# A change to a kernel

A Trainium2 kernel in Tile for eight cores. Each change is traced through the code before it is run; then its result is given, and at the end why.

## The inputs

From the reference program:

~~~python
D_MODEL = 1024
BATCH = 1
SEQ = 256
DEPTH = 1
HEAD_DIM = 64
H_SB = 6
H_MOBA = 5
H_DSA = 5
W_SB = H_SB * HEAD_DIM
W_MOBA = H_MOBA * HEAD_DIM
W_DSA = H_DSA * HEAD_DIM
MOBA_BLOCK = 256
MOBA_TOPK = 3
MOBA_Q_CHUNK = 64
DSA_TOPK_MAX = 256
IDX_HEADS = 8
IDX_DIM = 64
Q_BLOCK = 128
D_FF = -(-8 * D_MODEL // (3 * 256)) * 256
N_BRANCH = 3
D_IN = 3 * W_SB + 3 * W_MOBA + 3 * W_DSA + IDX_HEADS * IDX_DIM + IDX_DIM + IDX_HEADS + N_BRANCH * D_MODEL
RMS_EPS = 1e-6
NEG_BIG = -1e30
ALIBI_HEADS = H_MOBA + H_DSA
kernel_name = "hybrid_sb_moba_dsa_adaln_sandwich"
_drawn_inputs = setup_float32
def setup_float32(seed: int = 0) -> dict:
    key = jax.random.key(0)
    ks = jax.random.split(key, 16)
    nrm = lambda k, shape, s: jax.random.normal(k, shape, jnp.float32) * s
    L, D = DEPTH, D_MODEL
    return {
        "x": nrm(ks[0], (BATCH, SEQ, D), 1.0),
        "c": nrm(ks[1], (BATCH, D), 1.0),
        "w_ada": nrm(ks[2], (L, D, 6 * D), 0.5 * D ** -0.5),
        "b_ada": nrm(ks[3], (L, 6 * D), 0.01),
        "g_pre_mix": 1.0 + nrm(ks[4], (L, D), 0.02),
        "g_post_mix": 1.0 + nrm(ks[5], (L, D), 0.02),
        "w_in": nrm(ks[6], (L, D, D_IN), D ** -0.5),
        "b_gate": nrm(ks[7], (L, N_BRANCH * D), 0.01),
        "w_proj_sb": nrm(ks[8], (L, W_SB, D), W_SB ** -0.5),
        "w_proj_moba": nrm(ks[9], (L, W_MOBA, D), W_MOBA ** -0.5),
        "w_proj_dsa": nrm(ks[10], (L, W_DSA, D), W_DSA ** -0.5),
        "w_o": nrm(ks[11], (L, D, D), D ** -0.5),
        "g_pre_ffn": 1.0 + nrm(ks[12], (L, D), 0.02),
        "g_post_ffn": 1.0 + nrm(ks[13], (L, D), 0.02),
        "w_up": nrm(ks[14], (L, D, 2 * D_FF), D ** -0.5),
        "w_down": nrm(ks[15], (L, D_FF, D), D_FF ** -0.5),
    }
def setup_float32(seed=0):
    import zlib
    import numpy as np
    out = dict(_drawn_inputs(seed))
    spreads = {}
    factors = {'b_ada': 2.875,
     'g_pre_mix': 2.873,
     'g_post_mix': 8.0,
     'b_gate': 21.505,
     'g_pre_ffn': 22.579,
     'g_post_ffn': 33.176}
    for name, (base, spread) in spreads.items():
        noise = np.random.default_rng([zlib.crc32(name.encode()), seed]).standard_normal(out[name].shape)
        drawn = base * np.exp(spread * noise) if base else spread * noise
        out[name] = __import__('jax').numpy.asarray(drawn.astype(out[name].dtype))
    for name, factor in factors.items():
        out[name] = (out[name] * factor).astype(out[name].dtype)
    return out
def setup_inputs():
    return {k: jnp.asarray(v).astype(jnp.bfloat16) for k, v in setup_float32(0).items()}
~~~

## The kernel

This version passes the check below.

~~~python
import numpy as np
from concourse import mybir
import concourse.bass as bass
A = mybir.AluOpType
F = mybir.ActivationFunctionType
X = mybir.AxisListType.X
BF = mybir.dt.bfloat16
F32 = mybir.dt.float32
G8 = [list(range(8))]
ALL = ("core_a", "core_b", "hbm")
NEG = -1e30
def input_shard_spec():
    return {
        "c": (None, ALL),
        "w_ada": (None, ALL, None),
        "w_proj_sb": (None, None, ALL),
        "w_proj_moba": (None, None, ALL),
        "w_proj_dsa": (None, None, ALL),
        "w_o": (None, ALL, None),
        "w_down": (None, ALL, None),
    }
def _consts():
    import ml_dtypes
    bf = ml_dtypes.bfloat16
    q = np.arange(256)[:, None]
    k = np.arange(256)[None, :]
    strict = np.where(k < q, 0.0, 1.0)
    causal = np.where(k <= q, 0.0, 1.0)
    sl = (2.0 ** (-8.0 * np.arange(1, 11) / 10)).astype(np.float32)
    per = np.zeros(16, np.float32)
    per[6:11] = sl[0::2]
    per[11:16] = sl[1::2]
    al = np.zeros((32, 768), np.float32)
    r = per.copy()
    for i in range(3):
        p = r.astype(bf).astype(np.float32)
        al[i, 0:512] = np.repeat(p, 32)
        r = r - p
    al[0:3, 512:768] = np.arange(256, dtype=np.float32)[None]
    rep = NEG * np.tile(np.eye(32, dtype=np.float32), (1, 4))
    shared = np.concatenate([al, rep], 1)
    return np.concatenate([strict, causal, np.tile(shared, (8, 1))], 1).astype(np.float32).astype(bf)
def kernel(tc, ins, outs):
    with tc.manual_schedule():
        _body(tc, ins, outs)
def _body(tc, ins, outs):
    nc = tc.nc
    V, S, T, P = nc.vector, nc.scalar, nc.tensor, nc.gpsimd
    consts_d = nc.inline_tensor(_consts(), name="constsc")
    w_in = ins["w_in"][0]
    SYNC = mybir.DependencyInfo(mybir.DependencyClass.Sync, mybir.DependencyReason.DATA)
    def after(inst, on):
        tc.add_manual_dep(inst.ins, on.ins.name, SYNC, reason="pace")
    with tc.sbuf_pool(name="sb", bufs=1) as sb, tc.psum_pool(name="ps", bufs=1) as psp:
        n = [0]
        def t(shape, dt=F32, name=None):
            n[0] += 1
            return sb.tile(shape, dt, name=name or f"t{n[0]}")
        B = [psp.tile([128, 512], F32, name=f"bank{i}") for i in range(8)]
        x = t([128, 2, 1024], BF, "x")
        cc_ = t([128, 1], BF, "cc_")
        wa = t([128, 2048], BF, "wa")
        xo = t([128, 256], BF, "xo")
        wixk = t([128, 8, 72], BF, "wixk")
        wixq = t([128, 8, 512], BF, "wixq")
        prmA = t([56, 128], BF, "prmA")
        prmB = t([27, 128], BF, "prmB")
        cst = t([32, 1408], BF, "cst")
        mk = cst[:, 0:512].rearrange("p (a k) -> p a k", a=2)
        alib = cst[0:3, 512:1280]
        rep = cst[:, 1280:1408]
        msel = t([32, 256], BF, "msel")
        wqkv = t([128, 8, 384], BF, "wqkv")
        wg = t([128, 8, 3, 128], BF, "wg")
        wp = t([128, 8, 128], BF, "wp")
        wo = t([128, 1024], BF, "wo")
        wa2 = t([128, 4096], BF, "wa2")
        wup = t([128, 8, 2, 352], BF, "wup")
        wd = t([128, 3, 1024], BF, "wd")
        wz = t([128, 512], BF, "wz")
        idf = t([128, 128], F32, "idf")
        idb = t([128, 128], BF, "idb")
        onesf = t([128, 256], F32, "onesf")
        eps = t([128, 1], F32, "eps")
        G4 = t([128, 128], F32, "G4")
        repT = t([128, 32], F32, "repT")
        modp = t([128, 16], F32, "modp")
        modall = t([128, 8, 16], F32, "modall")
        modp2 = [t([128, 16], F32, f"modp2{i}") for i in range(2)]
        modall2 = [t([128, 8, 16], F32, f"modall2{i}") for i in range(2)]
        kixo = t([128, 32], F32, "kixo")
        kix = t([128, 8, 32], F32, "kix")
        ko = t([128, 256], BF, "ko")
        kall = t([128, 8, 256], BF, "kall")
        vo = t([128, 256], BF, "vo")
        vall = t([128, 8, 256], BF, "vall")
        qs = t([128, 8, 2, 32], BF, "qs")
        qall = t([128, 8, 64], BF, "qall")
        oT = [t([128, 4, 32], BF, f"oT{i}") for i in range(2)]
        oall = [t([128, 4, 8, 32], BF, f"oall{i}") for i in range(2)]
        yp = [t([128, 8, 32, 4], BF, f"yp{i}") for i in range(2)]
        yr = [t([128, 8, 128], BF, f"yr{i}") for i in range(2)]
        h2 = [t([128, 4, 32], BF, f"h2{i}") for i in range(2)]
        h2all = [t([128, 4, 8, 32], BF, f"h2all{i}") for i in range(2)]
        zp = [t([128, 8, 32, 4], BF, f"zp{i}") for i in range(2)]
        zr = [t([128, 8, 128], BF, f"zr{i}") for i in range(2)]
        fo = t([128, 256], BF, "fo")
        foall = t([128, 8, 256], BF, "foall")
        def load(out, in_, on=None):
            d = nc.sync.dma_start(out=out, in_=in_)
            if on is not None:
                after(d, on)
            return d
        xsrc = ins["x"][0].rearrange("(t p) d -> p t d", p=128)
        wqix = w_in[:, 3072:3584].rearrange("(k p) n -> p k n", p=128)
        load(x[:, 0, :], xsrc[:, 0, :])
        nc.scalar.dma_start(out=cc_[:], in_=ins["c"][0].rearrange("(p o) -> p o", o=1))
        load(x[:, 1, :], xsrc[:, 1, :])
        pid = nc.sync.partition_id()
        load(xo[:], ins["x"][0, bass.ds(pid * 32, 32), :].rearrange("r (a c) -> (r a) c", a=4))
        for i in range(2):
            nc.scalar.dma_start(out=wa[:, 1024 * i:1024 * i + 1024], in_=ins["w_ada"][0, :, 1024 * i:1024 * i + 1024])
        S.preload_act_table_set("natural_log_exp_and_others")
        load(prmA[0:48, :], ins["b_ada"][0].rearrange("(r p) -> r p", p=128))
        load(prmA[48:56, :], ins["g_pre_mix"][0].rearrange("(r p) -> r p", p=128))
        load(wixk[:], w_in[:, 3584:3656].rearrange("(k p) n -> p k n", p=128))
        load(wixq[:, 0:2, :], wqix[:, 0:2, :])
        V.memset(wz[:], 0.0)
        P.memset(eps[:], 1e-6)
        P.memset(idf[:], 1.0)
        P.affine_select(out=idf[:], in_=idf[:], pattern=[[1, 128]], compare_op=A.is_equal, fill=0.0, base=0, channel_multiplier=-1)
        P.tensor_copy(idb[:], idf[:])
        P.memset(G4[:], 1.0)
        g4 = G4[:].rearrange("p (g a) -> p g a", a=4)
        P.affine_select(out=g4, in_=g4, pattern=[[-4, 32], [0, 4]], compare_op=A.is_ge, fill=0.0, base=0, channel_multiplier=1)
        P.affine_select(out=g4, in_=g4, pattern=[[4, 32], [0, 4]], compare_op=A.is_ge, fill=0.0, base=3, channel_multiplier=-1)
        P.memset(onesf[:], 1.0)
        P.memset(qs[:], 0.0)
        def warm(k, b=7):
            for _ in range(k):
                T.matmul(B[b][:], wz[:, 0:128], wz[:], start=True, stop=True)
        with tc.collective(
            replica_groups=G8, sems=16,
            shared_outs=[modall[:], modall2[0][:], modall2[1][:], kix[:], kall[:], vall[:], qall[:], oall[0][:], oall[1][:], yr[0][:], yr[1][:], h2all[0][:], h2all[1][:], zr[0][:], zr[1][:], foall[:]],
        ) as cc:
            ns = [0]
            def send(*pairs, **kw):
                i = ns[0]
                ns[0] += 1
                inc = 0
                for dst, src, kw in pairs:
                    inc += cc.remote_dma_broadcast_einops(dst, src, remote_sem=cc.sems[i], **kw)
                cc.wait_inc(cc.sems[i], inc, acquire=[p[0] for p in pairs])
            AG2 = dict(repeat="R p f -> S p R f")
            AG3 = dict(repeat="R p c f -> S p c R f")
            A2A = dict(rearrange="R p S f -> S p R f")
            warm(9)
            e = t([128, 1])
            S.activation(e[:], cc_[:], F.Exp, scale=-1.0)
            ss = t([128, 2])
            ssb = t([128, 2])
            sq = t([128, 1024])
            sq2 = t([128, 1024])
            S.activation(sq[:], x[:, 0, :], F.Square, accum_out=ss[:, 0:1])
            S.activation(sq[:, 0:512], x[:, 1, 0:512], F.Square, accum_out=ssb[:, 0:1])
            V.tensor_scalar(out=e[:], in0=e[:], scalar1=1.0, scalar2=None, op0=A.add)
            V.reciprocal(e[:], e[:])
            ca = t([128, 1])
            V.tensor_tensor(out=ca[:], in0=e[:], in1=cc_[:], op=A.mult)
            chl = t([128, 2], BF)
            V.tensor_copy(chl[:, 0:1], ca[:])
            V.tensor_tensor(out=chl[:, 1:2], in0=ca[:], in1=chl[:, 0:1], op=A.subtract)
            V.scalar_tensor_tensor(out=sq2[:, 0:512], in0=x[:, 1, 512:1024], scalar=1.0, in1=x[:, 1, 512:1024], op0=A.mult, op1=A.mult, accum_out=ssb[:, 1:2])
            V.tensor_tensor(out=ss[:, 1:2], in0=ssb[:, 0:1], in1=ssb[:, 1:2], op=A.add)
            sso = t([128, 1])
            V.scalar_tensor_tensor(out=sq2[:, 512:768], in0=xo[:], scalar=1.0, in1=xo[:], op0=A.mult, op1=A.mult, accum_out=sso[:])
            rst = t([128, 2])
            S.activation(rst[:], ss[:], F.Ln, scale=1.0 / 1024, bias=eps[:])
            S.activation(rst[:], rst[:], F.Exp, scale=-0.5)
            D = t([128, 3, 2, 128], BF, "D")
            def diag_hi(i, r):
                S.activation(D[:, i, 0, :], idf[:], F.Copy, scale=r)
            def diag_lo(i, r):
                return V.scalar_tensor_tensor(out=D[:, i, 1, :], in0=idf[:], scalar=r, in1=D[:, i, 0, :], op0=A.mult, op1=A.subtract)
            diag_hi(1, rst[:, 1:2])
            pm = B[4]
            for j in range(16):
                T.matmul(pm[:, 2 * j:2 * j + 2], wa[:, 128 * j:128 * j + 128], chl[:], start=True, stop=True)
            T.matmul(B[5][:, 0:1], G4[:], sso[:], start=True, stop=True)
            warm(2)
            rso = t([128, 1])
            S.activation(rso[:], B[5][:, 0:1], F.Ln, scale=1.0 / 1024, bias=eps[:])
            S.activation(rso[:], rso[:], F.Exp, scale=-0.5)
            diag_hi(2, rso[:])
            modi = V.tensor_reduce(out=modp[:], in_=pm[:, 0:32].rearrange("p (j two) -> p j two", two=2), axis=X, op=A.add)
            V.tensor_scalar(out=D[:, 0, 0, :], in0=idb[:], scalar1=rst[:, 0:1], scalar2=None, op0=A.mult)
            send((modall[:], modp[:], AG2))
            lo0 = diag_lo(0, rst[:, 0:1])
            diag_lo(2, rso[:])
            diag_lo(1, rst[:, 1:2])
            V.tensor_reduce(out=repT[:], in_=idf[:].rearrange("p (m q) -> p q m", m=4), axis=X, op=A.add)
            load(wixq[:, 2:4, :], wqix[:, 2:4, :], lo0)
            load(wixq[:, 4:8, :], wqix[:, 4:8, :])
            load(prmB[24:27, :], ins["b_gate"][0].rearrange("(b r) -> b r", b=3)[:, bass.ds(pid * 128, 128)])
            for i, nm in enumerate(["g_post_mix", "g_pre_ffn", "g_post_ffn"]):
                load(prmB[8 * i:8 * i + 8, :], ins[nm][0].rearrange("(r p) -> r p", p=128))
            load(cst[:], consts_d[bass.ds(pid * 32, 32), :])
            def xt(tt, j0, j1):
                for j in range(j0, j1):
                    o = (j % 2) * 256 + tt * 128
                    for hl in range(2):
                        T.matmul(B[j // 2][:, o:o + 128], x[:, tt, 128 * j:128 * j + 128], D[:, tt, hl, :], start=(hl == 0), stop=(hl == 1))
            xt(0, 0, 8)
            prmT = t([128, 83], F32, "prmT")
            T.matmul(B[5][:, 128:184], prmA[:], idb[0:56, 0:56], start=True, stop=True)
            S.copy(prmT[:, 0:56], B[5][:, 128:184])
            for j in range(2):
                for hl in range(2):
                    T.matmul(B[6][:, 128 * j:128 * j + 128], xo[:, 128 * j:128 * j + 128], D[:, 2, hl, :], start=(hl == 0), stop=(hl == 1))
            xt(1, 0, 8)
            warm(3)
            m16 = t([128, 16], F32, "m16")
            V.tensor_reduce(out=m16[:], in_=modall[:].rearrange("p r f -> p f r"), axis=X, op=A.add)
            V.tensor_tensor(out=m16[:], in0=m16[:], in1=prmT[:, 0:16], op=A.add)
            a1 = t([128, 8], F32, "a1")
            V.scalar_tensor_tensor(out=a1[:], in0=m16[:, 8:16], scalar=1.0, in1=prmT[:, 48:56], op0=A.add, op1=A.mult)
            def ja(ap):
                return ap.rearrange("p (a j) -> p j a", j=2)
            ho = t([128, 8, 32], F32, "ho")
            V.tensor_tensor(out=ho[:].rearrange("p (j a) r -> p j r a", j=2), in0=B[6][:, 0:256].rearrange("p (j r a) -> p j r a", j=2, a=4), in1=ja(a1[:]).unsqueeze(2).broadcast_to([128, 2, 32, 4]), op=A.mult)
            V.tensor_tensor(out=ho[:].rearrange("p (j a) r -> p j a r", j=2), in0=ho[:].rearrange("p (j a) r -> p j a r", j=2), in1=ja(m16[:, 0:8]).unsqueeze(3).broadcast_to([128, 2, 4, 32]), op=A.add)
            hown = t([128, 8, 2, 32], BF, "hown")
            V.tensor_copy(hown[:, :, 0, :], ho[:])
            V.tensor_tensor(out=hown[:, :, 1, :], in0=ho[:], in1=hown[:, :, 0, :], op=A.subtract)
            hT = t([128, 8, 256], BF, "hT")
            def hchunk(j, eng):
                src = B[j // 2][:, (j % 2) * 256:(j % 2) * 256 + 256]
                if eng is S:
                    return S.activation(hT[:, j, :], src, F.Identity, scale=a1[:, j:j + 1], bias=m16[:, j:j + 1])
                return V.tensor_scalar(out=hT[:, j, :], in0=src, scalar1=a1[:, j:j + 1], scalar2=m16[:, j:j + 1], op0=A.mult, op1=A.add)
            for j in range(6):
                hch = hchunk(j, S)
            hchunk(6, V)
            korder = [2 * a + j for j in range(2) for a in range(4)]
            for i, k in enumerate(korder):
                for d in range(2):
                    T.matmul(B[4][64 * d:64 * d + 64, 0:64], wixk[:, k, 0:64], hown[:, i, :, :].rearrange("p a b -> p (a b)"), start=(i == 0), stop=(i == 7), tile_position=(0, 64 * d))
            kixi = V.tensor_reduce(out=kixo[:], in_=B[4][:, 0:64].rearrange("p (a b) -> p b a", a=2), axis=X, op=A.add)
            send((kix[:], kixo[:], AG2))
            hchunk(7, V)
            for i, k in enumerate(korder):
                for a in range(2):
                    T.matmul(B[5][0:32, 64:72], hown[:, i, a, :], wixk[:, k, 64:72], start=(i == 0 and a == 0), stop=(i == 7 and a == 1))
            w32 = t([32, 8], F32, "w32")
            S.copy(w32[:], B[5][0:32, 64:72])
            for m in range(4):
                for i, k in enumerate(korder):
                    T.matmul(B[6][:, 64 * m:64 + 64 * m], wixq[:, k, 128 * m:128 * m + 128], hown[:, i, :, :].rearrange("p a b -> p (a b)"), start=(i == 0), stop=(i == 7))
            qix = t([128, 4, 32], F32, "qix")
            V.tensor_reduce(out=qix[:], in_=B[6][:, 0:256].rearrange("p (m a b) -> p m b a", m=4, a=2), axis=X, op=A.add)
            for m in range(4):
                T.matmul(B[5][32 * m:32 * m + 32, 128:130], idf[0:32, 0:32], w32[:, 2 * m:2 * m + 2], start=True, stop=True, tile_position=(0, 32 * m))
            wv = t([128, 2], F32, "wv")
            S.copy(wv[:], B[5][:, 128:130])
            lw = t([128, 2, 32], F32, "lw")
            for par in range(2):
                V.tensor_scalar(out=lw[:, par, :], in0=repT[:], scalar1=wv[:, par:par + 1], scalar2=None, op0=A.mult)
            T.matmul(B[7][:, 0:27], prmB[:], idb[0:27, 0:27], start=True, stop=True)
            S.copy(prmT[:, 56:83], B[7][:, 0:27])
            for j in range(3):
                for i in range(2):
                    h = pid * 2 + i
                    ge6 = h >= 6
                    ge11 = h >= 11
                    base = h * 64 + ge6 * 768 + ge11 * 640
                    step = 384 - ge6 * 64
                    load(wqkv[:, :, j * 128 + i * 64: j * 128 + i * 64 + 64],
                         w_in[:, bass.ds(base + step * j, 64)].rearrange("(k p) n -> p k n", p=128), kixi if (i, j) == (0, 1) else None)
            wada2 = ins["w_ada"][0, :, 2048:6144]
            def load_wg(b, on=None):
                load(wg[:, :, b, :], w_in[:, bass.ds(pid * 128 + (3656 + 1024 * b), 128)].rearrange("(k p) n -> p k n", p=128), on)
            load_wg(0)
            load(wa2[:, 0:1024], wada2[:, 0:1024])
            kixf = kix[:].rearrange("p r f -> p (r f)")
            pl = [B[4][:, 0:256], B[5][:, 0:256]]
            for m in range(4):
                for par in range(2):
                    T.matmul(pl[par][32 * m:32 * m + 32, :], qix[64 * par:64 * par + 64, m, :], kixf[64 * par:64 * par + 64, :], start=True, stop=True, tile_position=(64 * par, 32 * m))
            warm(2)
            rl = t([128, 2, 256], F32, "rl")
            S.activation(rl[:, 0, :], pl[0], F.Relu)
            V.tensor_scalar(out=rl[:, 1, :], in0=pl[1], scalar1=0.0, scalar2=None, op0=A.max)
            for par in range(2):
                T.matmul(B[6][0:32, 0:256], lw[:, par, :], rl[:, par, :], start=(par == 0), stop=(par == 1))
            work = t([32, 256], F32, "work")
            V.scalar_tensor_tensor(out=work[:], in0=mk[:, 1, :], scalar=NEG, in1=B[6][0:32, 0:256], op0=A.mult, op1=A.add)
            m8 = t([32, 8], F32, "m8")
            def top_a():
                V.max(out=m8[:], in_=work[:])
            def top_b():
                return V.match_replace(out=work[:], in_to_replace=m8[:], in_values=work[:], imm_value=-3e38)
            for j in range(2):
                for k in range(8):
                    T.matmul(B[j][:, 0:256], wqkv[:, k, 128 * j:128 * j + 128], hT[:, k, :], start=(k == 0), stop=(k == 7))
            for tt in range(2):
                for k in range(8):
                    T.matmul(B[2][:, 128 * tt:128 * tt + 128], hT[:, k, 128 * tt:128 * tt + 128], wqkv[:, k, 256:384], start=(k == 0), stop=(k == 7))
            for i in range(2):
                S.activation(qs[64 * i:64 * i + 64, :, i, :], B[0][64 * i:64 * i + 64, 0:256].rearrange("p (s f) -> p s f", s=8), F.Copy, scale=0.125)
            S.copy(ko[:], B[1][:, 0:256])
            send((qall[:], qs[:].rearrange("p s i f -> p s (i f)"), A2A), (kall[:], ko[:], AG2))
            S.preload_act_table_set("softplus")
            vi = S.copy(vo[:], B[2][:, 0:256])
            send((vall[:], vo[:], AG2))
            for _ in range(6):
                top_a()
                top_b()
            kx = alib[:, 512:768]
            msk = [mk[:, 0, :], mk[:, 1, :], msel[:]]
            sc = [B[3][:, 0:256], B[4][:, 0:256], B[5][:, 0:256], B[6][:, 0:256]]
            def scores(t4):
                first = True
                if t4 > 0:
                    T.matmul(sc[t4], alib[:, 128 * t4:128 * t4 + 128], kx, start=True, stop=False)
                    first = False
                for j in range(4):
                    h = 4 * t4 + j
                    R, i = h // 2, h % 2
                    T.matmul(sc[t4][32 * j:32 * j + 32, :], qall[:, R, 32 * i:32 * i + 32], kall[:, R, :], start=first, stop=False, tile_position=(0, 32 * j))
            def masks(t4, parts):
                for j0, j1, m in parts:
                    T.matmul(sc[t4][32 * j0:32 * j1, :], rep[:, 32 * j0:32 * j1], msk[m], start=False, stop=True, tile_position=(0, 32 * j0))
            pt = [t([128, 256], BF, f"p{i}") for i in range(4)]
            PT = [t([128, 2, 128], BF, f"PT{i}") for i in range(4)]
            ptb = [B[0][:, 0:256], B[1][:, 0:256], B[0][:, 256:512], B[1][:, 256:512]]
            po = [B[2][:, 256:384], B[3][:, 256:384]]
            li = t([128, 4], F32, "li")
            nm = t([128, 4], F32, "nm")
            dg = t([128, 4, 128], BF, "dg")
            P.memset(li[0:64, 1:2], 1.0)
            def smax(t4, r0):
                V.tensor_reduce(out=nm[r0:128, t4:t4 + 1], in_=sc[t4][r0:128, :], axis=X, op=A.max, negate=True)
            def sexp(t4, r0):
                S.activation(pt[t4][r0:128, :], sc[t4][r0:128, :], F.Exp, bias=nm[r0:128, t4:t4 + 1], accum_out=li[r0:128, t4:t4 + 1])
            def sdiag(t4):
                V.reciprocal(li[:, t4:t4 + 1], li[:, t4:t4 + 1])
                V.tensor_scalar(out=dg[:, t4, :], in0=idb[:], scalar1=li[:, t4:t4 + 1], scalar2=None, op0=A.mult)
            def ptmm(t4):
                m = idb[:] if t4 == 0 else dg[:, t4, :]
                for kb in range(2):
                    T.matmul(ptb[t4][:, 128 * kb:128 * kb + 128], pt[t4][:, 128 * kb:128 * kb + 128], m, start=True, stop=True)
            def ptcopy(t4, eng):
                o = PT[t4][:].rearrange("p a b -> p (a b)")
                if eng is S:
                    S.copy(o, ptb[t4])
                else:
                    V.tensor_copy(o, ptb[t4])
            def pvmm(t4):
                for j in range(4):
                    h = 4 * t4 + j
                    R, i = h // 2, h % 2
                    for kb in range(2):
                        c0 = 128 * kb + 64 * i
                        T.matmul(po[t4 // 2][64 * i:64 * i + 64, 32 * (R % 4):32 * (R % 4) + 32], vall[:, R, c0:c0 + 64], PT[t4][:, kb, 32 * j:32 * j + 32], start=(kb == 0), stop=(kb == 1), tile_position=(0, 64 * i))
            hb = t([128, 3], F32, "hb")
            P.tensor_scalar(out=hb[:], in0=prmT[:, 80:83], scalar1=0.5, scalar2=None, op0=A.mult)
            gt = t([128, 3, 256], F32, "gt")
            pgs = [B[7][:, 0:256], B[1][:, 256:512], B[2][:, 0:256]]
            def gate(b):
                for k in range(8):
                    T.matmul(pgs[b], wg[:, k, b, :], hT[:, k, :], start=(k == 0), stop=(k == 7))
            def gtanh(b):
                S.activation(gt[:, b, :], pgs[b], F.Tanh, bias=hb[:, b:b + 1], scale=0.5)
            load_wg(1, vi)
            load_wg(2)
            load(wp[:, 0:3, :], ins["w_proj_sb"][0].rearrange("(k p) n -> p k n", p=128))
            load(wp[:, 3:5, :], ins["w_proj_moba"][0, 0:256].rearrange("(k p) n -> p k n", p=128))
            load(wp[0:64, 5, :], ins["w_proj_moba"][0, 256:320])
            load(wp[64:128, 5, :], ins["w_proj_dsa"][0, 0:64])
            load(wp[:, 6:8, :], ins["w_proj_dsa"][0, 64:320].rearrange("(k p) n -> p k n", p=128))
            load(wo[:], ins["w_o"][0])
            load(wa2[:, 1024:2048], wada2[:, 1024:2048])
            gate(0)
            scores(0)
            masks(0, [(0, 4, 0)])
            scores(1)
            masks(1, [(0, 2, 0), (2, 4, 1)])
            scores(2)
            scores(3)
            masks(2, [(0, 3, 1)])
            sp = [t([128, 256], F32, f"sp{i}") for i in range(2)]
            zc = [t([128, 256], F32, f"zc{i}") for i in range(2)]
            rc = [t([128, 256], F32, f"rc{i}") for i in range(2)]
            S.activation(sp[0][:], sc[0], F.Softplus)
            S.activation(sp[1][0:64, :], sc[1][0:64, :], F.Softplus)
            S.copy(zc[0][:], sc[0])
            S.copy(zc[1][0:64, :], sc[1][0:64, :])
            S.preload_act_table_set("exp_and_others")
            def scan(i, r1):
                V.tensor_tensor_scan(out=rc[i][0:r1, ::-1], data0=onesf[0:r1, :], data1=sp[i][0:r1, ::-1], initial=0.0, op0=A.mult, op1=A.add)
            def subz(i, r1):
                P.tensor_tensor(out=rc[i][0:r1, :], in0=zc[i][0:r1, :], in1=rc[i][0:r1, :], op=A.subtract)
            top_a()
            scan(0, 128)
            subz(0, 128)
            top_b()
            top_a()
            scan(1, 64)
            subz(1, 64)
            top_b()
            V.scalar_tensor_tensor(out=msel[:], in0=work[:], scalar=-2e38, in1=mk[:, 1, :], op0=A.is_gt, op1=A.max)
            smax(1, 64)
            gate(1)
            gtanh(0)
            S.activation(pt[0][:], rc[0][:], F.Exp)
            S.activation(pt[1][0:64, :], rc[1][0:64, :], F.Exp)
            ptmm(0)
            ptcopy(0, S)
            pvmm(0)
            gtanh(1)
            masks(2, [(3, 4, 2)])
            masks(3, [(0, 4, 2)])
            gate(2)
            sexp(1, 64)
            smax(2, 0)
            smax(3, 0)
            sexp(2, 0)
            sdiag(1)
            sexp(3, 0)
            sdiag(2)
            ptmm(1)
            ptcopy(1, S)
            ptmm(2)
            sdiag(3)
            ptcopy(2, S)
            pvmm(1)
            ptmm(3)
            pvmm(2)
            ptcopy(3, V)
            S.copy(oT[0][:].rearrange("p a b -> p (a b)"), po[0])
            send((oall[0][:], oT[0][:], AG3))
            pvmm(3)
            o2 = V.tensor_copy(oT[1][:].rearrange("p a b -> p (a b)"), po[1])
            send((oall[1][:], oT[1][:], AG3))
            gtanh(2)
            S.preload_act_table_set("natural_log_exp_and_others")
            def mod_part(bank, i):
                for j in range(16):
                    T.matmul(bank[:, 2 * j:2 * j + 2], wa2[:, 128 * (16 * i + j):128 * (16 * i + j) + 128], chl[:], start=True, stop=True)
                V.tensor_reduce(out=modp2[i][:], in_=bank[:, 0:32].rearrange("p (j two) -> p j two", two=2), axis=X, op=A.add)
                send((modall2[i][:], modp2[i][:], AG2))
            m32 = t([128, 32], F32, "m32")
            m32t = t([128, 4, 16], F32, "m32t")
            vec = t([128, 3, 8], F32, "vec")
            bc = t([128, 3, 2, 32, 4], F32, "bc")
            row = t([128, 3, 256], F32, "row")
            def mod_sum(i):
                a_ = modall2[i]
                m_ = m32[:, 16 * i:16 * i + 16]
                P.tensor_tensor(out=m32t[:], in0=a_[:, 0:4, :], in1=a_[:, 4:8, :], op=A.add)
                P.tensor_tensor(out=m32t[:, 0:2, :], in0=m32t[:, 0:2, :], in1=m32t[:, 2:4, :], op=A.add)
                P.tensor_tensor(out=m_, in0=m32t[:, 0, :], in1=m32t[:, 1, :], op=A.add)
                P.tensor_tensor(out=m_, in0=m_, in1=prmT[:, 16 + 16 * i:32 + 16 * i], op=A.add)
            def rowbc(v_):
                for j in range(2):
                    P.tensor_copy(bc[:, v_, j, :, :], ja(vec[:, v_, :])[:, j, :].unsqueeze(1).broadcast_to([128, 32, 4]))
            def rowvec(v_, bank, eng=S):
                for j in range(2):
                    T.matmul(bank[:, 128 * j:128 * j + 128], bc[:, v_, j, :, :].rearrange("p r a -> p (r a)"), idf[:], start=True, stop=True)
                if eng is S:
                    S.copy(row[:, v_, :], bank[:, 0:256])
                else:
                    V.tensor_copy(row[:, v_, :], bank[:, 0:256])
            mod_part(B[0], 0)
            mod_sum(0)
            P.tensor_tensor(out=vec[:, 0, :], in0=m32[:, 0:8], in1=prmT[:, 56:64], op=A.mult)
            rowbc(0)
            def load_up(g, kh, on=None):
                load(wup[:, 4 * kh:4 * kh + 4, g, :], ins["w_up"][0, 512 * kh:512 * kh + 512, bass.ds(pid * 352 + g * 2816, 352)].rearrange("(k p) n -> p k n", p=128), on)
            load(wa2[:, 2048:4096], wada2[:, 2048:4096], o2)
            load_up(0, 0)
            load_up(0, 1)
            groups = [
                [(0, 0, 128), (1, 0, 128), (2, 0, 128)],
                [(3, 0, 128), (4, 0, 128), (5, 0, 64)],
                [(5, 64, 128), (6, 0, 128), (7, 0, 128)],
            ]
            pb = [B[1][:, 0:256], B[5][:, 0:256], B[6][:, 0:256]]
            def proj(b, i):
                c, r0, r1 = groups[b][i]
                T.matmul(pb[b], wp[r0:r1, c, :], oall[c // 4][r0:r1, c % 4, :, :].rearrange("p r f -> p (r f)"), start=(i == 0), stop=(i == 2))
            mg = [t([128, 256], BF, f"mg{b}") for b in range(3)]
            mt = [t([128, 256], BF, f"mt{b}") for b in range(3)]
            for i in range(3):
                proj(0, i)
            V.scalar_tensor_tensor(out=mg[0][:], in0=gt[:, 0, :], scalar=1.0, in1=pb[0], op0=A.add, op1=A.mult)
            proj(1, 0)
            warm(1)
            proj(1, 1)
            proj(1, 2)
            for i in range(3):
                proj(2, i)
            V.scalar_tensor_tensor(out=mt[1][:], in0=gt[:, 1, :], scalar=1.0, in1=pb[1], op0=A.add, op1=A.mult)
            V.scalar_tensor_tensor(out=mt[2][:], in0=gt[:, 2, :], scalar=1.0, in1=pb[2], op0=A.add, op1=A.mult)
            V.tensor_tensor(out=mg[1][:], in0=mt[1][:], in1=mg[0][:], op=A.add)
            V.tensor_tensor(out=mg[2][:], in0=mt[2][:], in1=mg[1][:], op=A.add)
            def evac(src, dst, a, scale, eng):
                out = dst[:, :, :, a]
                in_ = src.rearrange("p (s r) -> p s r", s=8)
                if eng is S:
                    return S.activation(out, in_, F.Copy, scale=scale)
                return V.tensor_scalar(out=out, in0=in_, scalar1=scale, scalar2=None, op0=A.mult)
            warm(3)
            yb = [0, 2, 3, 4, 1, 5, 6, 7]
            for j in range(2):
                for a in range(4):
                    c = 2 * a + j
                    py = B[yb[4 * j + a]][:, 0:256]
                    T.matmul(py, wo[:, 128 * c:128 * c + 128], mg[2][:], start=True, stop=True)
                    ye = evac(py, yp[j], a, 0.5, S if a % 2 == 0 else V)
                send((yr[j][:], yp[j][:].rearrange("p s r a -> p s (r a)"), A2A))
            load_up(1, 0, ye)
            load_up(1, 1)
            rowvec(0, B[0])
            mod_part(B[2], 1)
            mod_sum(1)
            P.tensor_scalar(out=vec[:, 1, :], in0=m32[:, 16:24], scalar1=1.0, scalar2=None, op0=A.add)
            P.tensor_tensor(out=vec[:, 1, :], in0=vec[:, 1, :], in1=prmT[:, 64:72], op=A.mult)
            rowbc(1)
            P.tensor_tensor(out=vec[:, 2, :], in0=m32[:, 24:32], in1=prmT[:, 72:80], op=A.mult)
            rowbc(2)
            warm(3)
            scr = t([128, 256], F32, "scr")
            scr2 = t([128, 256], F32, "scr2")
            def rstd(cols, dst):
                for i, ap in enumerate(cols):
                    T.matmul(dst, G4[:], ap, start=(i == 0), stop=(i == len(cols) - 1))
                r = t([128, 1])
                S.activation(r[:], dst, F.Ln, scale=1.0 / 1024, bias=eps[:])
                S.activation(r[:], r[:], F.Exp, scale=-0.5)
                return r
            def normed_add(src, ys, gg, base, out, slot):
                q2 = t([128, 2])
                u = t([128, 256])
                for j in range(2):
                    y = ys[j][:, 0:128]
                    for R in range(8):
                        T.matmul(y, src[j][:, R, :], idb[:], start=(R == 0), stop=(R == 7))
                    S.activation(scr[:, 128 * j:128 * j + 128], y, F.Square, accum_out=q2[:, j:j + 1])
                    V.tensor_tensor(out=u[:, 128 * j:128 * j + 128], in0=y, in1=gg[:, 128 * j:128 * j + 128], op=A.mult)
                r = rstd([q2[:, 0:1], q2[:, 1:2]], slot)
                return V.scalar_tensor_tensor(out=out, in0=u[:], scalar=r[:], in1=base, op0=A.mult, op1=A.add)
            x1 = t([128, 256], F32, "x1")
            normed_add(yr, [B[3], B[4]], row[:, 0, :], xo[:], x1[:], B[1][:, 0:1])
            q2 = t([128, 2])
            S.activation(scr[:, 0:128], x1[:, 0:128], F.Square, accum_out=q2[:, 0:1])
            V.scalar_tensor_tensor(out=scr2[:, 0:128], in0=x1[:, 128:256], scalar=1.0, in1=x1[:, 128:256], op0=A.mult, op1=A.mult, accum_out=q2[:, 1:2])
            rowvec(1, B[0], V)
            r2 = rstd([q2[:, 0:1], q2[:, 1:2]], B[5][:, 4:5])
            warm(3)
            h2t = t([128, 256], BF, "h2t")
            for j in range(2):
                V.scalar_tensor_tensor(out=h2t[:, 128 * j:128 * j + 128], in0=x1[:, 128 * j:128 * j + 128], scalar=r2[:], in1=row[:, 1, 128 * j:128 * j + 128], op0=A.mult, op1=A.mult)
            S.preload_act_table_set("silu_and_others")
            for j in range(2):
                hp = B[5 + j][:, 256:384]
                T.matmul(hp, h2t[:, 128 * j:128 * j + 128], idb[:], start=True, stop=True)
                h2i = V.tensor_tensor(out=h2[j][:], in0=hp.rearrange("p (r a) -> p a r", a=4), in1=ja(m32[:, 8:16])[:, j, :].unsqueeze(2).broadcast_to([128, 4, 32]), op=A.add)
                send((h2all[j][:], h2[j][:], dict(repeat="R p a f -> S p a R f")))
            load(wd[:, 0:2, :], ins["w_down"][0, 0:256].rearrange("(k p) n -> p k n", p=128), h2i)
            load(wd[0:96, 2, :], ins["w_down"][0, 256:352])
            warm(4)
            at = t([128, 3, 256], BF, "at")
            th = t([128, 3, 256], F32, "th")
            ub = [[B[0][:, 0:256], B[1][:, 0:256]], [B[5][:, 0:256], B[6][:, 0:256]], [B[2][:, 0:256], B[3][:, 0:256]]]
            def up(j, m, g):
                M = 128 if m < 2 else 96
                for a in range(4):
                    T.matmul(ub[m][g][0:M, :], wup[:, 2 * a + j, g, 128 * m:128 * m + M], h2all[j][:, a, :, :].rearrange("p r f -> p (r f)"), start=(j == 0 and a == 0), stop=(j == 1 and a == 3))
            for m in range(3):
                for g in range(2):
                    up(0, m, g)
            for m in range(3):
                M = 128 if m < 2 else 96
                for g in range(2):
                    up(1, m, g)
                S.activation(th[0:M, m, :], ub[m][0][0:M, :], F.Silu)
                V.tensor_tensor(out=at[0:M, m, :], in0=ub[m][1][0:M, :], in1=th[0:M, m, :], op=A.mult)
            zs = [4, 7, 0, 1, 5, 6, 2, 3]
            def down(i, ms):
                c = 2 * (i % 4) + i // 4
                for m in ms:
                    M = 128 if m < 2 else 96
                    T.matmul(B[zs[i]][:, 0:256], wd[0:M, m, 128 * c:128 * c + 128], at[0:M, m, :], start=(m == 0), stop=(m == 2))
            for i in range(4):
                down(i, (0, 1))
            for i in range(8):
                down(i, (2,) if i < 4 else (0, 1, 2))
                evac(B[zs[i]][:, 0:256], zp[i // 4], i % 4, 1.0, S if i % 2 == 0 else V)
                if i % 4 == 3:
                    send((zr[i // 4][:], zp[i // 4][:].rearrange("p s r a -> p s (r a)"), A2A))
            S.preload_act_table_set("natural_log_exp_and_others")
            rowvec(2, B[4])
            warm(3, 7)
            normed_add(zr, [B[0], B[1]], row[:, 2, :], x1[:], fo[:], B[5][:, 8:9])
            for i in range(2):
                send((foall[64 * i:64 * i + 64], fo[64 * i:64 * i + 64, :], AG2))
        osrc = outs[0][0].rearrange("(R r) (a c) -> (r a) R c", r=32, a=4)
        nc.sync.dma_start(out=osrc[0:64], in_=foall[0:64])
        nc.scalar.dma_start(out=osrc[64:128], in_=foall[64:128])
~~~

## The check

Each version is built for the chip and then run in the instruction-level simulator with its race detector on. The run must end, and the outputs must be finite and agree with the reference within bounds. A version can fail by a data race, a semaphore race, a deadlock, NaN or inf, wrong values, a read of memory that it has not written, or a refusal by the build. The simulator fills memory that was never written with NaN and refuses most reads of bytes that still belong to an earlier tile. Tile gives a tile its slot at its first write; tiles of one tag take their slots in the order in which the code first writes them, while other ready work may be reordered; a deadlock over slots is found when the kernel is built.

## Change 1, to the kernel above

~~~diff
--- before.py
+++ after.py
@@ -114,13 +114,13 @@
         xsrc = ins["x"][0].rearrange("(t p) d -> p t d", p=128)
         wqix = w_in[:, 3072:3584].rearrange("(k p) n -> p k n", p=128)
         load(x[:, 0, :], xsrc[:, 0, :])
-        nc.scalar.dma_start(out=cc_[:], in_=ins["c"][0].rearrange("(p o) -> p o", o=1))
+        S.preload_act_table_set("natural_log_exp_and_others")
+        P.dma_start(out=cc_[:], in_=ins["c"][0].rearrange("(p o) -> p o", o=1))
         load(x[:, 1, :], xsrc[:, 1, :])
+        P.dma_start(out=wa[:, 0:1024], in_=ins["w_ada"][0, :, 0:1024])
         pid = nc.sync.partition_id()
         load(xo[:], ins["x"][0, bass.ds(pid * 32, 32), :].rearrange("r (a c) -> (r a) c", a=4))
-        for i in range(2):
-            nc.scalar.dma_start(out=wa[:, 1024 * i:1024 * i + 1024], in_=ins["w_ada"][0, :, 1024 * i:1024 * i + 1024])
-        S.preload_act_table_set("natural_log_exp_and_others")
+        load(wa[:, 1024:2048], ins["w_ada"][0, :, 1024:2048])
         load(prmA[0:48, :], ins["b_ada"][0].rearrange("(r p) -> r p", p=128))
         load(prmA[48:56, :], ins["g_pre_mix"][0].rearrange("(r p) -> r p", p=128))
         load(wixk[:], w_in[:, 3584:3656].rearrange("(k p) n -> p k n", p=128))
@@ -175,30 +175,30 @@
             sso = t([128, 1])
             V.scalar_tensor_tensor(out=sq2[:, 512:768], in0=xo[:], scalar=1.0, in1=xo[:], op0=A.mult, op1=A.mult, accum_out=sso[:])
             rst = t([128, 2])
+            rso = t([128, 1])
+            D = t([128, 3, 2, 128], BF, "D")
+            prmT = t([128, 83], F32, "prmT")
             S.activation(rst[:], ss[:], F.Ln, scale=1.0 / 1024, bias=eps[:])
             S.activation(rst[:], rst[:], F.Exp, scale=-0.5)
-            D = t([128, 3, 2, 128], BF, "D")
+            pm = B[4]
+            for j in range(8):
+                T.matmul(pm[:, 2 * j:2 * j + 2], wa[:, 128 * j:128 * j + 128], chl[:], start=True, stop=True)
+            T.matmul(B[5][:, 0:1], G4[:], sso[:], start=True, stop=True)
+            for j in range(8, 16):
+                T.matmul(pm[:, 2 * j:2 * j + 2], wa[:, 128 * j:128 * j + 128], chl[:], start=True, stop=True)
+            S.activation(rso[:], B[5][:, 0:1], F.Ln, scale=1.0 / 1024, bias=eps[:])
+            S.activation(D[:, 1, 0, :], idf[:], F.Copy, scale=rst[:, 1:2])
+            S.activation(rso[:], rso[:], F.Exp, scale=-0.5)
             def diag_hi(i, r):
-                S.activation(D[:, i, 0, :], idf[:], F.Copy, scale=r)
+                V.tensor_scalar(out=D[:, i, 0, :], in0=idb[:], scalar1=r, scalar2=None, op0=A.mult)
             def diag_lo(i, r):
                 return V.scalar_tensor_tensor(out=D[:, i, 1, :], in0=idf[:], scalar=r, in1=D[:, i, 0, :], op0=A.mult, op1=A.subtract)
-            diag_hi(1, rst[:, 1:2])
-            pm = B[4]
-            for j in range(16):
-                T.matmul(pm[:, 2 * j:2 * j + 2], wa[:, 128 * j:128 * j + 128], chl[:], start=True, stop=True)
-            T.matmul(B[5][:, 0:1], G4[:], sso[:], start=True, stop=True)
-            warm(2)
-            rso = t([128, 1])
-            S.activation(rso[:], B[5][:, 0:1], F.Ln, scale=1.0 / 1024, bias=eps[:])
-            S.activation(rso[:], rso[:], F.Exp, scale=-0.5)
-            diag_hi(2, rso[:])
+            diag_hi(0, rst[:, 0:1])
             modi = V.tensor_reduce(out=modp[:], in_=pm[:, 0:32].rearrange("p (j two) -> p j two", two=2), axis=X, op=A.add)
-            V.tensor_scalar(out=D[:, 0, 0, :], in0=idb[:], scalar1=rst[:, 0:1], scalar2=None, op0=A.mult)
             send((modall[:], modp[:], AG2))
             lo0 = diag_lo(0, rst[:, 0:1])
+            diag_hi(2, rso[:])
             diag_lo(2, rso[:])
-            diag_lo(1, rst[:, 1:2])
-            V.tensor_reduce(out=repT[:], in_=idf[:].rearrange("p (m q) -> p q m", m=4), axis=X, op=A.add)
             load(wixq[:, 2:4, :], wqix[:, 2:4, :], lo0)
             load(wixq[:, 4:8, :], wqix[:, 4:8, :])
             load(prmB[24:27, :], ins["b_gate"][0].rearrange("(b r) -> b r", b=3)[:, bass.ds(pid * 128, 128)])
@@ -210,19 +210,20 @@
                     o = (j % 2) * 256 + tt * 128
                     for hl in range(2):
                         T.matmul(B[j // 2][:, o:o + 128], x[:, tt, 128 * j:128 * j + 128], D[:, tt, hl, :], start=(hl == 0), stop=(hl == 1))
+            T.matmul(B[7][:, 0:56], prmA[:], idb[0:56, 0:56], start=True, stop=True)
+            S.copy(prmT[:, 0:56], B[7][:, 0:56])
+            warm(1, 6)
             xt(0, 0, 8)
-            prmT = t([128, 83], F32, "prmT")
-            T.matmul(B[5][:, 128:184], prmA[:], idb[0:56, 0:56], start=True, stop=True)
-            S.copy(prmT[:, 0:56], B[5][:, 128:184])
             for j in range(2):
                 for hl in range(2):
                     T.matmul(B[6][:, 128 * j:128 * j + 128], xo[:, 128 * j:128 * j + 128], D[:, 2, hl, :], start=(hl == 0), stop=(hl == 1))
+            m16 = t([128, 16], F32, "m16")
+            V.tensor_reduce(out=m16[:], in_=modall[:].rearrange("p r f -> p f r"), axis=X, op=A.add)
+            diag_lo(1, rst[:, 1:2])
+            V.tensor_tensor(out=m16[:], in0=m16[:], in1=prmT[:, 0:16], op=A.add)
+            a1 = t([128, 8], F32, "a1")
             xt(1, 0, 8)
             warm(3)
-            m16 = t([128, 16], F32, "m16")
-            V.tensor_reduce(out=m16[:], in_=modall[:].rearrange("p r f -> p f r"), axis=X, op=A.add)
-            V.tensor_tensor(out=m16[:], in0=m16[:], in1=prmT[:, 0:16], op=A.add)
-            a1 = t([128, 8], F32, "a1")
             V.scalar_tensor_tensor(out=a1[:], in0=m16[:, 8:16], scalar=1.0, in1=prmT[:, 48:56], op0=A.add, op1=A.mult)
             def ja(ap):
                 return ap.rearrange("p (a j) -> p j a", j=2)
@@ -267,6 +268,7 @@
                 V.tensor_scalar(out=lw[:, par, :], in0=repT[:], scalar1=wv[:, par:par + 1], scalar2=None, op0=A.mult)
             T.matmul(B[7][:, 0:27], prmB[:], idb[0:27, 0:27], start=True, stop=True)
             S.copy(prmT[:, 56:83], B[7][:, 0:27])
+            V.tensor_reduce(out=repT[:], in_=idf[:].rearrange("p (m q) -> p q m", m=4), axis=X, op=A.add)
             for j in range(3):
                 for i in range(2):
                     h = pid * 2 + i
@@ -333,28 +335,26 @@
             pt = [t([128, 256], BF, f"p{i}") for i in range(4)]
             PT = [t([128, 2, 128], BF, f"PT{i}") for i in range(4)]
             ptb = [B[0][:, 0:256], B[1][:, 0:256], B[0][:, 256:512], B[1][:, 256:512]]
-            po = [B[2][:, 256:384], B[3][:, 256:384]]
-            li = t([128, 4], F32, "li")
+            po = [B[2][:, 256:384], B[4][:, 256:384]]
+            lb = [B[2][:, 384:512], B[4][:, 384:512]]
+            onesb = t([128, 64], BF, "onesb")
+            P.memset(onesb[:], 1.0)
             nm = t([128, 4], F32, "nm")
-            dg = t([128, 4, 128], BF, "dg")
-            P.memset(li[0:64, 1:2], 1.0)
             def smax(t4, r0):
                 V.tensor_reduce(out=nm[r0:128, t4:t4 + 1], in_=sc[t4][r0:128, :], axis=X, op=A.max, negate=True)
             def sexp(t4, r0):
-                S.activation(pt[t4][r0:128, :], sc[t4][r0:128, :], F.Exp, bias=nm[r0:128, t4:t4 + 1], accum_out=li[r0:128, t4:t4 + 1])
-            def sdiag(t4):
-                V.reciprocal(li[:, t4:t4 + 1], li[:, t4:t4 + 1])
-                V.tensor_scalar(out=dg[:, t4, :], in0=idb[:], scalar1=li[:, t4:t4 + 1], scalar2=None, op0=A.mult)
+                S.activation(pt[t4][r0:128, :], sc[t4][r0:128, :], F.Exp, bias=nm[r0:128, t4:t4 + 1])
             def ptmm(t4):
-                m = idb[:] if t4 == 0 else dg[:, t4, :]
                 for kb in range(2):
-                    T.matmul(ptb[t4][:, 128 * kb:128 * kb + 128], pt[t4][:, 128 * kb:128 * kb + 128], m, start=True, stop=True)
-            def ptcopy(t4, eng):
-                o = PT[t4][:].rearrange("p a b -> p (a b)")
+                    T.matmul(ptb[t4][:, 128 * kb:128 * kb + 128], pt[t4][:, 128 * kb:128 * kb + 128], idb[:], start=True, stop=True)
+            def ptcopy(t4, eng, kb=None):
+                o, i_ = PT[t4][:].rearrange("p a b -> p (a b)"), ptb[t4]
+                if kb is not None:
+                    o, i_ = PT[t4][:, kb, :], i_[:, 128 * kb:128 * kb + 128]
                 if eng is S:
-                    S.copy(o, ptb[t4])
+                    S.copy(o, i_)
                 else:
-                    V.tensor_copy(o, ptb[t4])
+                    V.tensor_copy(o, i_)
             def pvmm(t4):
                 for j in range(4):
                     h = 4 * t4 + j
@@ -362,10 +362,13 @@
                     for kb in range(2):
                         c0 = 128 * kb + 64 * i
                         T.matmul(po[t4 // 2][64 * i:64 * i + 64, 32 * (R % 4):32 * (R % 4) + 32], vall[:, R, c0:c0 + 64], PT[t4][:, kb, 32 * j:32 * j + 32], start=(kb == 0), stop=(kb == 1), tile_position=(0, 64 * i))
+                    if h >= 6:
+                        for kb in range(2):
+                            T.matmul(lb[t4 // 2][64 * i:64 * i + 64, 32 * (R % 4):32 * (R % 4) + 32], onesb[:], PT[t4][:, kb, 32 * j:32 * j + 32], start=(kb == 0), stop=(kb == 1), tile_position=(0, 64 * i))
             hb = t([128, 3], F32, "hb")
             P.tensor_scalar(out=hb[:], in0=prmT[:, 80:83], scalar1=0.5, scalar2=None, op0=A.mult)
             gt = t([128, 3, 256], F32, "gt")
-            pgs = [B[7][:, 0:256], B[1][:, 256:512], B[2][:, 0:256]]
+            pgs = [B[7][:, 0:256], B[3][:, 256:512], B[3][:, 0:256]]
             def gate(b):
                 for k in range(8):
                     T.matmul(pgs[b], wg[:, k, b, :], hT[:, k, :], start=(k == 0), stop=(k == 7))
@@ -396,53 +399,48 @@
             S.copy(zc[0][:], sc[0])
             S.copy(zc[1][0:64, :], sc[1][0:64, :])
             S.preload_act_table_set("exp_and_others")
-            def scan(i, r1):
+            def sbsum(i, r1):
                 V.tensor_tensor_scan(out=rc[i][0:r1, ::-1], data0=onesf[0:r1, :], data1=sp[i][0:r1, ::-1], initial=0.0, op0=A.mult, op1=A.add)
-            def subz(i, r1):
                 P.tensor_tensor(out=rc[i][0:r1, :], in0=zc[i][0:r1, :], in1=rc[i][0:r1, :], op=A.subtract)
             top_a()
-            scan(0, 128)
-            subz(0, 128)
+            sbsum(0, 128)
             top_b()
             top_a()
-            scan(1, 64)
-            subz(1, 64)
+            sbsum(1, 64)
             top_b()
             V.scalar_tensor_tensor(out=msel[:], in0=work[:], scalar=-2e38, in1=mk[:, 1, :], op0=A.is_gt, op1=A.max)
             smax(1, 64)
             gate(1)
-            gtanh(0)
             S.activation(pt[0][:], rc[0][:], F.Exp)
-            S.activation(pt[1][0:64, :], rc[1][0:64, :], F.Exp)
             ptmm(0)
             ptcopy(0, S)
-            pvmm(0)
-            gtanh(1)
+            S.activation(pt[1][0:64, :], rc[1][0:64, :], F.Exp)
             masks(2, [(3, 4, 2)])
             masks(3, [(0, 4, 2)])
             gate(2)
-            sexp(1, 64)
             smax(2, 0)
             smax(3, 0)
+            sexp(1, 64)
+            ptmm(1)
             sexp(2, 0)
-            sdiag(1)
             sexp(3, 0)
-            sdiag(2)
-            ptmm(1)
-            ptcopy(1, S)
+            ptcopy(1, V)
             ptmm(2)
-            sdiag(3)
+            pvmm(0)
+            pvmm(1)
             ptcopy(2, S)
-            pvmm(1)
             ptmm(3)
+            ptcopy(3, V, 0)
+            ptcopy(3, S, 1)
             pvmm(2)
-            ptcopy(3, V)
-            S.copy(oT[0][:].rearrange("p a b -> p (a b)"), po[0])
+            V.tensor_copy(oT[0][:, 0:3, :].rearrange("p a b -> p (a b)"), po[0][:, 0:96])
+            V.tensor_tensor(out=oT[0][:, 3, :], in0=po[0][:, 96:128], in1=lb[0][:, 96:128], op=A.divide)
             send((oall[0][:], oT[0][:], AG3))
             pvmm(3)
-            o2 = V.tensor_copy(oT[1][:].rearrange("p a b -> p (a b)"), po[1])
+            o2 = V.tensor_tensor(out=oT[1][:].rearrange("p a b -> p (a b)"), in0=po[1], in1=lb[1], op=A.divide)
             send((oall[1][:], oT[1][:], AG3))
-            gtanh(2)
+            for b in range(3):
+                gtanh(b)
             S.preload_act_table_set("natural_log_exp_and_others")
             def mod_part(bank, i):
                 for j in range(16):
~~~

### Trace

1. The diff, hunk by hunk.
 - Head loads: `cc_` and `wa[:, 0:1024]` move to the gpsimd queue, `wa[:, 1024:2048]` to sync; the act table preload moves up.
 - Norm section: `rso`, `D`, `prmT` are declared earlier; the 16 `wa` matmuls are split 8/8 around the `G4` matmul; `diag_hi` moves to V with `idb`; `D[:, 1, 0, :]` is written directly by S; `diag_lo(1, ...)` and the `repT` reduce are removed here.
 - Transpose section: the `prmA` transpose moves to `B[7][:, 0:56]`; `warm(1, 6)` is added; `m16` and `diag_lo(1)` come before `xt(1, 0, 8)`.
 - Index section: the `repT` reduce reappears after `S.copy(prmT[:, 56:83], ...)`.
 - Attention helpers: `li` and `dg` are gone; `po[1]` moves to `B[4][:, 256:384]`; `lb` in `B[2]` and `B[4]` columns 384:512 and `onesb` are added; `pgs` moves to both halves of `B[3]`.
 - Attention schedule: reordered, with normalisation by `A.divide` after PV, and the tanh calls last.

2. Head loads. `P.dma_start(out=cc_[:], ...)` moves bf16 to bf16, so no cast is involved. `wa` halves are 0:1024 and 1024:2048, together all 2048 columns. Matmuls j=0..7 read columns 0 to 1023 and j=8..15 read 1024 to 2047. Every column has a writer before its read, and the tile dependencies carry the waits.

3. Norm section. Is `D` complete before `xt`? `D[:, 0, 0, :]` comes from `diag_hi(0, ...)`, `D[:, 0, 1, :]` from `diag_lo(0, ...)`. `D[:, 2]` gets `diag_hi(2, rso[:])` then `diag_lo(2, rso[:])`. `D[:, 1, 0, :]` is written by `S.activation(D[:, 1, 0, :], idf[:], F.Copy, scale=rst[:, 1:2])`, and `diag_lo(1, rst[:, 1:2])` stands before `xt(1, 0, 8)`. All six slices precede their matmuls. `rso` is written by the Ln before the Exp rewrites it.

4. `pm` is `B[4]`; each matmul writes two columns with `start=True`, `stop=True`, so cleared bits of neighbours matter to no open group. Column 0 of `B[5]` is a separate bank.

5. Transpose of `prmA`. `B[7][:, 0:56]` was last used by `warm`, a TensorE write. The copy to `prmT[:, 0:56]` follows, and `m16` reads `prmT[:, 0:16]` later. `warm(1, 6)` writes `B[6]` before the `xo` matmuls restart those columns with `start=(hl == 0)`. Later `warm(3)` writes `B[7]` after the copy has been issued as a reader, a dependency that Tile tracks.

6. `repT`. Who writes it, and when? The removed line was `V.tensor_reduce(out=repT[:], in_=idf[:].rearrange("p (m q) -> p q m", m=4), axis=X, op=A.add)` in the norm section, well ahead of use. The reader is `V.tensor_scalar(out=lw[:, par, :], in0=repT[:], scalar1=wv[:, par:par + 1], ...)` for par=0 and par=1. In the changed file the order is: `wv` copy, `lw = t(...)`, par=0 read of `repT`, par=1 read of `repT`, the `prmB` matmul, `S.copy(prmT[:, 56:83], ...)`, and only then the reduce that fills `repT`.

7. Can anything rescue that read? A search of the printed code for other writers of `repT` finds only its declaration, `repT = t([128, 32], F32, "repT")`. It is not in `shared_outs`, receives no memset, and no DMA lands in it. The body is traced once, so there is no earlier pass to leave data. Both the read and the reduce run on V; the read is earlier in program order, and the dependency recorded between them is a write after a read, which holds the reduce back. The pool has `bufs=1` and each tile has its own name, so no earlier tile fills those bytes under this name. At the first read the tile has had no first write, hence not even a slot by then. This is a read of 32 fp32 columns on 128 partitions that nothing wrote.

8. Where it would go: `lw` feeds `T.matmul(B[6][0:32, 0:256], lw[:, par, :], rl[:, par, :], ...)`, then `work`, the top-k and `msel`. The memory fill is NaN, so bad data would spread from there; but the unwritten read comes before any such result.

9. Attention banks, briefly. `gate(2)` writes `B[3][:, 0:256]`, which was `sc[0]`; its readers `S.activation(sp[0][:], sc[0], F.Softplus)` and `S.copy(zc[0][:], sc[0])` precede it. `gate(1)` uses the upper half of `B[3]`, starting after the `sc[0]` group has ended. `po[1]` and `lb[1]` share `B[4]` with `sc[1]`, but are first written by `pvmm(2)`, after `sexp(1, 64)` read the scores.

10. The `lb` columns. `pvmm(1)` covers h=4..7; h=6,7 give R=3, i=0,1, columns 96:128 over both 64-partition halves. The divide reads exactly `lb[0][:, 96:128]`. `pvmm(2)` and `pvmm(3)` cover h=8..15: R=4..7, columns 0:128, all of `lb[1]`. `onesb` is memset on P and is 64 wide, matching 64 output partitions. Every column is written.

11. The divide operands. `V.tensor_tensor(out=oT[0][:, 3, :], in0=po[0][:, 96:128], in1=lb[0][:, 96:128], op=A.divide)` takes two tensor inputs from PSUM, as does the `oT[1]` divide. The Trainium skill's PSUM page says a VectorE instruction may take at most one such input, and that the second is read as zeros with no error reported. That is a second fault, on the chip a division by zero; the same page names no refusal, and whether the builder checks it cannot be seen here. In program order it stands long after the `lw` read.

12. Remaining reorder. `ptcopy(3, V, 0)` and `ptcopy(3, S, 1)` split `PT[3]` by kb, both from `ptb[3]`, ahead of `pvmm(3)`. `ptmm(1)` follows both writers of `pt[1]`: partitions 0:64 from the Exp, 64:128 from `sexp(1, 64)`. The three `gtanh` calls precede the merges that read `gt`, and their banks `B[7]` and `B[3]` get no other write between the gates and those calls. Nothing further arises from this reorder.

13. Weighing. The read of `repT` before its only writer holds on every schedule and is met first in program order. The double PSUM operand comes later; it could surface earlier only as a refusal at build time, for which no printed line gives support. The forecast is a read of never-written memory at the first `lw` instruction.

Verdict before the run: it reads memory that it has not written, or goes out of bounds (chance of passing: 3 in 100).

### Result

The version was refused by the build.

~~~text
AssertionError: tensor_tensor: in0 and in1 cannot both be in PSUM; an instruction reads at most one non-scalar input from PSUM (copy one to SBUF first)
~~~

## Trying a fix

Step 11 found this fault: the message's `in0` and `in1` are `po[0]` and `lb[0]`, in B[2], at the first divide; `po[1]` and `lb[1]`, in B[4], repeat it. Reciprocals in SBUF supply the second operand. The unwritten `repT` of steps 6 and 7 is mended too.

~~~diff
--- before.py
+++ after.py
@@ -264,4 +264,5 @@
             wv = t([128, 2], F32, "wv")
             S.copy(wv[:], B[5][:, 128:130])
+            V.tensor_reduce(out=repT[:], in_=idf[:].rearrange("p (m q) -> p q m", m=4), axis=X, op=A.add)
             lw = t([128, 2, 32], F32, "lw")
             for par in range(2):
@@ -269,5 +270,4 @@
             T.matmul(B[7][:, 0:27], prmB[:], idb[0:27, 0:27], start=True, stop=True)
             S.copy(prmT[:, 56:83], B[7][:, 0:27])
-            V.tensor_reduce(out=repT[:], in_=idf[:].rearrange("p (m q) -> p q m", m=4), axis=X, op=A.add)
             for j in range(3):
                 for i in range(2):
@@ -341,4 +341,5 @@
             P.memset(onesb[:], 1.0)
             nm = t([128, 4], F32, "nm")
+            li = t([128, 160], F32, "li")
             def smax(t4, r0):
                 V.tensor_reduce(out=nm[r0:128, t4:t4 + 1], in_=sc[t4][r0:128, :], axis=X, op=A.max, negate=True)
@@ -435,8 +436,10 @@
             pvmm(2)
             V.tensor_copy(oT[0][:, 0:3, :].rearrange("p a b -> p (a b)"), po[0][:, 0:96])
-            V.tensor_tensor(out=oT[0][:, 3, :], in0=po[0][:, 96:128], in1=lb[0][:, 96:128], op=A.divide)
+            V.reciprocal(li[:, 0:32], lb[0][:, 96:128])
+            V.tensor_tensor(out=oT[0][:, 3, :], in0=po[0][:, 96:128], in1=li[:, 0:32], op=A.mult)
             send((oall[0][:], oT[0][:], AG3))
             pvmm(3)
-            o2 = V.tensor_tensor(out=oT[1][:].rearrange("p a b -> p (a b)"), in0=po[1], in1=lb[1], op=A.divide)
+            V.reciprocal(li[:, 32:160], lb[1])
+            o2 = V.tensor_tensor(out=oT[1][:].rearrange("p a b -> p (a b)"), in0=po[1], in1=li[:, 32:160], op=A.mult)
             send((oall[1][:], oT[1][:], AG3))
             for b in range(3):
~~~

Each multiply now has one PSUM input and one SBUF input, and `repT` is written before both `lw` reads. The new `li` takes 640 bytes per partition and `onesb` 128, less than the 1040 of the removed `li` and `dg`. The written columns match the later reads. The remaining risk is a fault in the reordered attention or the gpsimd loads that the refusal hid; none is visible in the bank uses, so a pass is likely. Chance of passing: 88 in 100.

The patched version passed the check.

The run confirms that the patched version builds and passes, though not on a chip. The patch cures the fault and gives up the `A.divide` form for two reciprocals and multiplies. The `repT` hunk was not tested alone. The cause ties the message to "the first divide", but the message names no call, so that is only likely.

## Why change 1 failed

The deciding rule is one non-scalar PSUM input per instruction; it comes from the message, and the Trainium skill's PSUM page states the same limit. Before change 1 the normaliser was folded into `dg` ahead of the transpose matmul, so each copy of `po` to `oT` had a single PSUM input and no divide was needed after PV.

On a chip. The build refuses this version, so no program exists and nothing reaches a chip.

The trace in hindsight. Step 11 saw the two PSUM inputs and named the rule. Its remark that a builder check "cannot be seen here" was fair, but its division by zero on the chip cannot occur, since the build refuses the version. Step 13 went wrong by treating that silence as grounds against a refusal. The check's own list of failures names "a refusal by the build".

Step 13 allowed that a refusal would surface earlier, but still based its forecast on the read being "met first in program order". The check builds each version and then runs it, so a refusal anywhere in the body comes before any read is executed, however early that read stands.

The `repT` read of steps 6 to 8 is real on the printed lines, but no run shows its outcome. The patched version does not have it: the reduce into `repT` now stands just before `lw` is declared, ahead of both reads, and the late one is gone.

To carry over. When a change moves an operand into PSUM, such as a normaliser beside the value it divides, check each VectorE call that reads it for two PSUM tensor inputs; a per-partition pointer scalar does not count. Rank such a `tensor_tensor` as a build refusal, ahead of any fault that needs the program to run.
